# A change to a kernel

A Trainium2 kernel in raw Bass. Each change is traced through the code before it is run; then its result is given, and at the end why.

## The inputs

From the reference program:

~~~python
D_MODEL = 1024
BATCH = 1
SEQ = 256
DEPTH = 2
HEAD_DIM = 64
ROPE_THETA = 10000.0
EPS = 1e-6
SWA_WIDTH = D_MODEL // 2
SWA_Q_HEADS = SWA_WIDTH // HEAD_DIM
SWA_KV_HEADS = SWA_Q_HEADS // 4
SWA_GROUP = SWA_Q_HEADS // SWA_KV_HEADS
WINDOW = 128
BLOCK = 128
DIFF_V_DIM = 2 * HEAD_DIM
DIFF_WIDTH = D_MODEL - SWA_WIDTH
DIFF_HEADS = DIFF_WIDTH // DIFF_V_DIM
MIX_WIDTH = SWA_WIDTH + DIFF_WIDTH
COL_QA = SWA_Q_HEADS * HEAD_DIM
COL_KA = SWA_KV_HEADS * HEAD_DIM
COL_VA = SWA_KV_HEADS * HEAD_DIM
COL_QD = DIFF_HEADS * 2 * HEAD_DIM
COL_KD = DIFF_HEADS * 2 * HEAD_DIM
COL_VD = DIFF_HEADS * DIFF_V_DIM
IN_COLS = COL_QA + COL_KA + COL_VA + COL_QD + COL_KD + COL_VD
SPLITS = [COL_QA, COL_QA + COL_KA, COL_QA + COL_KA + COL_VA,
          COL_QA + COL_KA + COL_VA + COL_QD,
          COL_QA + COL_KA + COL_VA + COL_QD + COL_KD]
D_FF = 3584
N_EXPERTS = 8
TOP_K = 2
MOE_ROWS = 256
N_DENSE = (DEPTH + 1) // 2
N_MOE = DEPTH // 2
N_MOD = 6
def setup_inputs(seed: int = 0) -> dict:
    key = jax.random.key(seed)
    ks = jax.random.split(key, 24)
    f32 = jnp.float32
    nrm = lambda k, shape, s: jax.random.normal(k, shape, f32) * s
    D, F, E = D_MODEL, D_FF, N_EXPERTS
    return {
        "x": nrm(ks[0], (BATCH, SEQ, D), 1.0),
        "c": nrm(ks[1], (BATCH, D), 1.0),
        "positions": jnp.broadcast_to(jnp.arange(SEQ, dtype=jnp.int32)[None, :], (BATCH, SEQ)),
        "ada_w": nrm(ks[2], (DEPTH, D, N_MOD * D), D ** -0.5),
        "ada_b": nrm(ks[3], (DEPTH, N_MOD * D), 0.02),
        "norm_mix_g": 1.0 + nrm(ks[4], (DEPTH, D), 0.02),
        "norm_ffn_g": 1.0 + nrm(ks[5], (DEPTH, D), 0.02),
        "w_in": nrm(ks[6], (DEPTH, D, IN_COLS), D ** -0.5),
        "w_out": nrm(ks[7], (DEPTH, MIX_WIDTH, D), MIX_WIDTH ** -0.5),
        "sink": nrm(ks[8], (DEPTH, SWA_Q_HEADS), 0.5),
        "lam_q1": nrm(ks[9], (DEPTH, HEAD_DIM), 0.1),
        "lam_k1": nrm(ks[10], (DEPTH, HEAD_DIM), 0.1),
        "lam_q2": nrm(ks[11], (DEPTH, HEAD_DIM), 0.1),
        "lam_k2": nrm(ks[12], (DEPTH, HEAD_DIM), 0.1),
        "subln_g": 1.0 + nrm(ks[13], (DEPTH, DIFF_V_DIM), 0.02),
        "ffn_w_gate": nrm(ks[14], (N_DENSE, D, F), D ** -0.5),
        "ffn_w_up": nrm(ks[15], (N_DENSE, D, F), D ** -0.5),
        "ffn_w_down": nrm(ks[16], (N_DENSE, F, D), F ** -0.5),
        "router_w": nrm(ks[17], (N_MOE, D, E), D ** -0.5),
        "moe_w_gate": nrm(ks[18], (N_MOE, E, D, F), D ** -0.5),
        "moe_w_up": nrm(ks[19], (N_MOE, E, D, F), D ** -0.5),
        "moe_w_down": nrm(ks[20], (N_MOE, E, F, D), F ** -0.5),
        "final_g": 1.0 + nrm(ks[21], (D,), 0.02),
    }
def setup_inputs(seed=0):
    import zlib
    import numpy as np
    out = dict(_drawn_inputs(seed))
    spreads = {}
    factors = {'norm_mix_g': 2.72,
     'sink': 64.0,
     'lam_q1': 4.274,
     'lam_q2': 2.974,
     'subln_g': 3.343,
     'final_g': 7.581}
    for name, (base, spread) in spreads.items():
        noise = np.random.default_rng([zlib.crc32(name.encode()), seed]).standard_normal(out[name].shape)
        drawn = base * np.exp(spread * noise) if base else spread * noise
        out[name] = __import__('jax').numpy.asarray(drawn.astype(out[name].dtype))
    for name, factor in factors.items():
        out[name] = (out[name] * factor).astype(out[name].dtype)
    return out
~~~

## The kernel

This version passes the check below. Parts that the changes do not touch are left out, as marked.

~~~python
import collections
import math
from contextlib import ExitStack
import numpy as np
import concourse.bass as bass
from concourse import mybir
ALU = mybir.AluOpType
ACT = mybir.ActivationFunctionType
AX_X = mybir.AxisListType.X
F32 = mybir.dt.float32
F32R = mybir.dt.float32r
I32 = mybir.dt.int32
U32 = mybir.dt.uint32
P = 128
D = 1024
SEQ = 256
DEPTH = 2
NT = SEQ // P
KD = D // P
HEAD = 64
# ... lines 21 to 30 left out
N_EXP = 8
# ... lines 32 to 39 left out
IN_CHUNKS = 5
OUT_CHUNKS = 2
ADA_CHUNKS = 12
RING = 3
SPARE = (RING, RING + 1)
ADA_FIRST = 4
ADA_LATER = [[(layer, n) for n in range(ADA_FIRST, ADA_CHUNKS)] for layer in range(DEPTH)]
ADA_STEP = [0, 1, 2, 3, 4, 5, 6, 7]
ADA_DENSE = [(1, n) for n in range(ADA_FIRST)]
# ... lines 49 to 55 left out
IN_ORDER = [(0, 0), (1, 0), (0, 1), (1, 1)] + [(c, t) for c in range(2, IN_CHUNKS) for t in range(NT)]
IN_BANK = [0, 1, 2, 3, 4, 5, 6, 7, 0, 1]
OUT_ORDER = [(0, 0), (1, 0), (0, 1), (1, 1)]
OUT_BANK = {(0, 0): 2, (1, 0): 4, (0, 1): 3, (1, 1): 5}
# ... lines 60 to 66 left out
NPH = 4
WIDE = (1024, 1024, 1024, 512)
HU = 256
# ... lines 70 to 76 stand in the diff
SLOT_PASSES = ("A", "ABX", "X", "AX", "X", "AB", "A", "A")
GROUPS = ((0,), (1, 2), (3, 4), (5, 6), (7,))
OVER_PASSES = "AB"
# ... lines 80 to 88 left out
MOST = max(GROUP_CAP)
GROUP_AT = [0, max(GROUP_CAP[0::2])]
ROWS_WIDE = GROUP_AT[1] + max(GROUP_CAP[1::2])
UNIT_BANKS = {"A": (0, 1), "B": (2, 3), "X": (4,)}
# ... lines 93 to 110 left out
def chunk_order():
    order = []
    for s, n in STEPS:
        order += [("gu", s, n, i) for i in range(GU_CHUNKS[n])]
        for t, m in ended_by(s, n):
            order += [("down", t, m, i) for i in range(DOWN_CHUNKS[m])]
    return order
def plan_chunks():
    queue, loads, before, plan = list(FIRST_USE), [0] * RAWS, [None] * RAWS, {}
    for g, chunk in enumerate(chunk_order()):
# ... lines 121 to 126 left out
        before[b] = g
    return plan, before[ROWS_BUF]
CHUNK_PLAN, ROWS_FREE = plan_chunks()
N_CHUNKS = len(CHUNK_PLAN)
# ... lines 131 to 142 left out
Signals = collections.namedtuple(
    "Signals", "loaded used silu act turned copied pick gathered rows y stored")
class MainSlot:
    def __init__(self, s):
        j = GROUP_OF[s]
        self.s, self.passes, self.rows_at = s, SLOT_PASSES[s], GROUP_AT[j % 2] + SLOT_BASE[s] - GROUP_BASE[j]
        self.down_at, self.down_free, self.starts = DOWN_AT[s], DOWN_FREE[s], s not in SHARES_BANK
    def at(self, n):
        return STEPS.index((self.s, n)) + 1
    def buffer(self, *chunk):
        return CHUNK_PLAN[(chunk[0], self.s, *chunk[1:])][1]
    def loaded(self, *chunk):
        return 32 * CHUNK_PLAN[(chunk[0], self.s, *chunk[1:])][2]
    def used(self, *chunk):
        return CHUNK_PLAN[(chunk[0], self.s, *chunk[1:])][0] + 1
# ... lines 158 to 171 left out
def tiles_of(n):
    return (1, 0) if n == 2 * DEPTH else (0, 1)
# ... lines 174 to 180 left out
def plan_ring():
    loads, holder, plan = [0] * (RING + 2), [None] * (RING + 2), {}
    def put(name, slot, holds):
        plan[name] = (slot, holder[slot], loads[slot] + 16)
        loads[slot] += 16
        holder[slot] = holds
    def mixer(layer, at):
        for c in range(IN_CHUNKS) if layer else range(2, IN_CHUNKS):
            put(("in", layer, c), (at + c) % RING, ("split", IN_BASE[layer] + 2 * c + 2))
        last = (at + IN_CHUNKS) % RING
        put(("out", layer, 0), last, ("split", OUT_BASE[layer] + 2))
# ... lines 192 to 198 stand in the diff
        put(("ada", 0, n), n % 2, ("ada", n + 1))
    for c in range(2):
        put(("in", 0, c), 2, ("split", 2 * c + 2))
    mixer(0, ADA_FIRST)
# ... lines 203 to 206 left out
    for (of, n), slot in zip(ADA_DENSE, ADA_DENSE_SLOT):
        put(("ada", of, n), slot, ("ada", ADA_CHUNKS * of + n + 1))
# ... lines 209 to 211 left out
def build(nc, x_in, c_in, positions, inv_freq, ada_w, ada_b, mix_g, ffn_g, w_in, w_out, sink,
# ... lines 213 to 215 left out
    with ExitStack() as ctx:
# ... lines 217 to 221 left out
        def place(name, shape, dtype, at=None):
            words = int(np.prod(shape[1:]))
            size = words * 4
            return nc.alloc_sbuf_tensor_at(name, shape, dtype, offset=region(size) if at is None else at)
# ... lines 226 to 233 left out
        spare = {slot: raw[r] for slot, r in zip(SPARE, (3, 5))}
# ... lines 235 to 253 left out
        fing = place("fing", [P, D], F32)
# ... lines 255 to 262 left out
        lamv = place("lamv", [P, 4, DEPTH * HEAD], F32, at + 13312)
        subg = place("subg", [P, DEPTH, P], F32, at + 15360)
# ... lines 265 to 277 left out
        pick = place("pick", [P, NT, MOST], F32, at_pick)
# ... lines 279 to 281 left out
        ident = place("ident", [P, P], F32)
        iota_row = place("iota_row", [P, MOST], F32)
        ones = place("ones", [P, P], F32)
        before = place("before", [P, P], F32)
# ... lines 286 to 294 left out
        sinks = place("sinks", [P, DEPTH * N_WIN], F32)
        negsink = place("negsink", [P, DEPTH * N_WIN], F32)
        lams = place("lams", [P, 2, DEPTH], F32)
        lame = place("lame", [P, 2, DEPTH], F32)
        neglam = place("neglam", [P, DEPTH], F32)
        subgs = place("subgs", [P, DEPTH, P], F32)
# ... lines 301 to 306 stand in the diff
        modc = place("modc", [P, DEPTH, 6, KD], F32)
        A = place("A", [P, DEPTH, 2, KD], F32)
        half_neg = place("half_neg", [P, 8], F32)
# ... lines 310 to 377 left out
        y_rows = nc.dram_tensor("y_rows_of_slots", (OVER_BASE + MAX_OVER * OVER_CAP, D), F32, kind="Internal").ap()
        y_over = y_rows[OVER_BASE:].rearrange("(o p) n -> o p n", p=OVER_CAP)
        assert top[0] <= nc.sbuf_usable_end, top[0]
        ps = ctx.enter_context(nc.psum_tensor("ps", [P, 8, 512], F32))
# ... lines 382 to 392 left out
        ada_used, mod_ready, cols_ps, cols_ready = sem("ada_used"), sem("mod_ready"), sem("cols_ps"), sem("cols_ready")
        gate_mix, gate_ff = sem("gate_mix"), sem("gate_ff")
        sq_done, ms_done, rstd_done, xn_done = sem("sq_done"), sem("ms_done"), sem("rstd_done"), sem("xn_done")
# ... lines 396 to 405 left out
        router_ready, shift_ps, logit_ps = sem("router_ready"), sem("shift_ps"), sem("logit_ps")
        ffn_sq, xt_ps, xt_done = sem("ffn_sq"), sem("xt_ps"), sem("xt_done")
        first_gathered, first_rows = sem("first_gathered"), sem("first_rows")
# ... lines 409 to 417 left out
        main = signals("m_", m_loaded)
# ... lines 419 to 480 left out
        def held(slot):
            return W[:, slot, :] if slot < RING else spare[slot][:]
        def halves(hslot):
            return (Hg[:, hslot, :], Lg[:, hslot, :]) if hslot < 2 else (Hd[:], Ld[:])
        def straight_parts(kind, layer, c):
            base = IN_BASE[layer] + 2 * c + (IN_PARTS if kind == "out" else 0)
            n = PART if kind == "out" or c < IN_CHUNKS - 1 else PART // 2
            i = c + (IN_CHUNKS if kind == "out" else 0)
            hslot = 2 if (kind, c) == ("out", 1) else i % 2
            for h in range(2):
                if hslot == 2:
                    freed = 0
                elif i >= 2:
                    freed = base + h - 3
                elif layer:
# ... lines 496 to 498 left out
                yield base + h, plan[(kind, layer, c)][0], hslot, h * n, n, freed
# ... lines 500 to 507 left out
        def _(sp):
            def free(holder):
                if holder is None:
                    return
                what, value = holder
                if what == "ada":
                    sp.wait_ge(ada_used, value)
                elif what == "parts":
# ... lines 516 to 519 left out
            def load(name, dst, src):
                slot, holder, _ = plan[name]
                free(holder)
                sp.dma_start(dst, src).then_inc(w_loaded[slot], 16)
            def ada(chunks):
                for layer, n in chunks:
                    slot = plan[("ada", layer, n)][0]
                    load(("ada", layer, n), held(slot).rearrange("p (k n) -> p k n", k=2),
# ... lines 528 to 540 left out
            def columns_in(layer):
                for c in range(IN_CHUNKS) if layer else range(2, IN_CHUNKS):
                    n = 512 if c < IN_CHUNKS - 1 else 256
                    slot = plan[("in", layer, c)][0]
                    load(("in", layer, c), W[:, slot, 0:KD * n].rearrange("p (k n) -> p k n", k=KD),
                         in_v[layer, :, :, 512 * c:512 * c + n])
            def columns_out(layer, c):
                slot = plan[("out", layer, c)][0]
                load(("out", layer, c), W[:, slot, :].rearrange("p (k n) -> p k n", k=KD),
                     out_v[layer, :, :, 512 * c:512 * c + 512])
            def mixer(layer):
# ... lines 552 to 557 stand in the diff
                with sp.Fori(0, NB) as j:
                    for c in range(2):
                        value = j * PARTS + (FF_BASE[0] - PARTS + 2 * c + 2)
# ... lines 561 to 573 left out
            def load_chunk(z, sig, e, kind, n, i):
                b = z.buffer(kind, n, i)
                if kind == "gu":
                    per = CH // (2 * WIDE[n])
                    dst = gu_view(raw[b], n)
                    for g, view in enumerate((moe_gate_v, moe_up_v)):
                        src = view[bass.ds(e, 1), :, per * i:per * i + per, 1024 * n:1024 * n + WIDE[n]]
                        sp.dma_start(dst[:, :, g, :], src.rearrange("a p k n -> p (a k) n")).then_inc(
                            sig.loaded[b], 16)
                else:
                    dst = raw[b][:].rearrange("p (j n) -> p j n", n=D)
                    for h in range(2):
                        src = moe_down_v[bass.ds(e, 1), 2 * n + i, :, 2 * h:2 * h + 2, :]
# ... lines 587 to 603 stand in the diff
                    with sp.Fori(0, MAX_OVER) as o:
                        used = sp.value_load(table[0:1, 1, bass.ds(o, 1)], min_val=0, max_val=1)
                        with sp.If(used > 0):
                            e = sp.value_load(table[0:1, 0, bass.ds(o + N_EXP, 1)], min_val=0, max_val=N_EXP - 1)
                            z = OverSlot(o)
                            for p, (kind, n, i) in enumerate(OVER_ORDER):
                                if p < OVER_RING:
                                    sp.wait_ge(main.used, ROWS_FROM)
                                else:
                                    sp.wait_ge(over.used, z.used(*OVER_ORDER[p - OVER_RING]))
                                load_chunk(z, over, e, kind, n, i)
# ... lines 615 to 623 stand in the diff
                        sp.wait_ge(main.stored, STORED[LAST])
                        sp.dma_start(done_mark[0:1, :], inv_freq[0:1, 0:1]).then_inc(y_early, 16)
                    if s not in expert:
# ... lines 627 to 629 left out
                    g, b, _, prior = CHUNK_PLAN[(kind, s, n, i)]
                    if prior is None:
                        first_free(b)
                    else:
                        sp.wait_ge(main.used, prior + 1)
                    load_chunk(MainSlot(s), main, expert[s], kind, n, i)
# ... lines 636 to 646 left out
            sp.wait_ge(ada_used, ADA_CHUNKS)
# ... lines 648 to 651 left out
            for i in range(2 * NT):
                t, cols = tiles_of(2 * DEPTH)[i // 2], slice(512 * (i % 2), 512 * (i % 2) + 512)
# ... lines 654 to 657 left out
        def _(pool):
            pool.memset(ident[:], 0.0).then_inc(setup_done, 1)
            pool.memset(mask[:], 0.0).then_inc(setup_done, 1)
            pool.memset(ones[:], 1.0).then_inc(setup_done, 1)
            pool.memset(half_neg[:], -0.5).then_inc(setup_done, 1)
            pool.wait_ge(setup_done, 4)
            pool.affine_select(out=ident[:], in_=ident[:], compare_op=ALU.not_equal, fill=1.0, base=0,
                               pattern=[[-1, P]], channel_multiplier=1).then_inc(setup_done, 1)
            pool.affine_select(out=before[:], in_=ones[:], compare_op=ALU.is_gt, fill=0.0, base=0,
# ... lines 667 to 677 left out
            pool.affine_select(out=tri[:], in_=ones[:, 0:(N_EXP + 1) * N_EXP].rearrange("p (e n) -> p e n", n=N_EXP),
# ... lines 679 to 693 left out
            for layer in range(DEPTH):
# ... lines 695 to 709 left out
            pool.wait_ge(main.used, ROWS_FREE + 1)
# ... lines 711 to 719 left out
        def _(act):
# ... lines 721 to 814 left out
            def dense():
# ... lines 816 to 853 left out
                def last():
# ... lines 855 to 873 left out
            def silu(sig, z, n):
                a, b = wide_passes(z.passes), 2 if n < NPH - 1 else 1
                act.wait_ge(sig.used, z.used("gu", n, GU_CHUNKS[n] - 1))
# ... lines 877 to 881 left out
                i.then_inc(sig.silu, 1)
            def turned_units(sig, z, n):
                j = 4 if n < NPH - 1 else 2
                act.wait_ge(sig.turned, z.at(n))
# ... lines 886 to 892 left out
                i.then_inc(sig.copied, 1)
            def modulated_rows(sig, count, at, n, banks):
                act.wait_ge(sig.gathered, count)
# ... lines 896 to 898 left out
                a.then_inc(sig.rows, 1)
            def modulated_group(j, banks):
                modulated_rows(main, j, GROUP_AT[j % 2], GROUP_CAP[j], banks)
            def store_rows(sig, z, to):
                act.wait_ge(sig.y, z.s + 1)
                for c in z.passes:
                    r = pass_row(z.passes, c)
                    for h in range(STORES[c]):
                        n, w = PASS_ROWS[c], D // STORES[c]
                        src = ysbX[n * h:n * h + n, :] if c == "X" else ysb[n * h:n * h + n, z.down_at[c][0] - 5, :]
                        act.dma_start(to(r, n, slice(w * h, w * h + w)), src).then_inc(sig.stored, 16)
            def store_main(s):
                store_rows(main, MainSlot(s),
                           lambda r, n, cols: y_rows[SLOT_BASE[s] + r:SLOT_BASE[s] + r + n, cols])
            def step(s, n):
                z = MainSlot(s)
# ... lines 915 to 921 left out
                silu(main, z, n)
                turned_units(main, z, n)
# ... lines 924 to 939 left out
            def experts():
                act.wait_ge(gate_ff, 8 * 16 * DEPTH)
                for k in range(KD):
                    if k % 2 == 0:
                        act.wait_ge(first_gathered, k // 2 + 1)
# ... lines 945 to 976 left out
            act.dma_start(fing[:], final_g.partition_broadcast(P)).then_inc(late_loaded, 16)
# ... lines 978 to 980 left out
                act.dma_start(dst, src).then_inc(bias_loaded, 16)
            attention(0)
# ... lines 983 to 989 stand in the diff
            square(1, 0)
            high_part(FF_BASE[0], plan["dense"], 0, 2)
# ... lines 992 to 1022 left out
        def _(dve):
            step = Count(dve_step)
            def then(instruction):
                dve.wait_ge(dve_step, step.mark(instruction))
# ... lines 1027 to 1032 left out
            def straight(kind, layer, c):
                for q, wslot, hslot, off, n, _ in straight_parts(kind, layer, c):
                    low(q, wslot, hslot, off, n)
            def low_of(kind, layer, c, h):
                low(*list(straight_parts(kind, layer, c))[h][:-1])
# ... lines 1038 to 1058 left out
            def differences():
                dve.wait_ge(consts_loaded, CONSTS)
                for i in range(2):
                    then(dve.tensor_tensor(lamv[:, 2 * i, :], lamv[:, 2 * i, :], lamv[:, 2 * i + 1, :], ALU.mult))
                    last = dve.reduce_sum(lams[:, i, :], lamv[:, 2 * i, :].rearrange("p (l n) -> p l n", l=DEPTH), AX_X)
                last.then_inc(lam_dot, 1)
                dve.wait_ge(lam_exp, 1)
                then(dve.tensor_tensor(neglam[:], lame[:, 1, :], lame[:, 0, :], ALU.subtract))
                for layer in range(DEPTH):
# ... lines 1068 to 1078 left out
            def mod_round(layer, r):
                dve.wait_ge(ada_used, ADA_CHUNKS * layer + 4 * r + 4)
                dve.wait_ge(bias_loaded, 192 if layer else 64)
                bank = 7 if (layer, r) == (1, 0) else 2
                dve.tensor_tensor(modrow[:, r, :], ps[:, bank, :], modrow[:, r, :], ALU.add).then_inc(mod_ready, 1)
            def lead_round(n):
                rows, block, cols = lead_block(n)
                s, a = LEAD[n]
                dve.wait_ge(ada_used, n + 1)
# ... lines 1088 to 1139 left out
            def normal(n, i):
                t = tiles_of(n)[i]
                dve.wait_ge(rstd_done, NT * n + i + 1)
                if n < 4:
                    dve.tensor_scalar(xn[:, t, :], x[:, t, :], rstd[:, t:t + 1], None, ALU.mult).then_inc(xn_done, 1)
                else:
                    for h in range(2):
                        cols = slice(512 * h, 512 * h + 512)
                        dve.scalar_tensor_tensor(out=xn[:, t, cols], in0=x[:, t, cols], scalar=rstd[:, t:t + 1],
                                                 in1=fing[:, cols], op0=ALU.mult, op1=ALU.mult).then_inc(out_ready, 1)
# ... lines 1150 to 1165 left out
            def rope(layer, c, t):
# ... lines 1167 to 1176 left out
                bank = ps[:, IN_BANK[j], :]
                last = None
                for col, heads, tile in ROPE_GROUPS[c]:
# ... lines 1180 to 1191 left out
                    last = dve.tensor_tensor(qk[:, t, tile * P:tile * P + heads * HEAD],
                                             rope_a[:, 0:heads * HEAD], rope_b[:, 0:heads * HEAD], ALU.add)
                    if tile == 4:
                        for h in range(2):
                            at = (tile + 1) * P + (1 - h) * HEAD
                            last = dve.tensor_tensor(qk[:, t, at:at + HEAD], rope_a[:, h * HEAD:h * HEAD + HEAD],
                                                     rope_b[:, h * HEAD:h * HEAD + HEAD], ALU.add)
                for col, n, to in V_GROUPS[c]:
                    last = dve.tensor_copy(v[:, t, to:to + n], bank[:, col:col + n])
                last.then_inc(rope_done, 1)
# ... lines 1202 to 1294 left out
            def dense():
# ... lines 1296 to 1333 left out
                def last():
# ... lines 1335 to 1364 left out
            def picks_of(j):
                then(dve.tensor_scalar(rel[:], dest_f[:], -float(GROUP_BASE[j]), None, ALU.add))
                if j == 1:
                    dve.wait_ge(first_gathered, KD // 2)
                else:
                    dve.wait_ge(main.gathered, j - 1)
                picks(rel, GROUP_CAP[j], then).then_inc(main.pick, 1)
            def gated(sig, z, n):
                a, b = wide_passes(z.passes), 2 if n < NPH - 1 else 1
                dve.wait_ge(sig.silu, z.at(n))
# ... lines 1375 to 1380 left out
                i.then_inc(sig.act, 1)
            def output_rows(sig, z):
                a = wide_passes(z.passes)
                dve.wait_ge(sig.used, z.used("down", NPH - 1, 0))
                if "X" in z.passes:
                    bank, col = z.down_at["X"]
                    i = dve.tensor_tensor(ysbX[:], ps[:, bank, col:col + HU], gateX[:], ALU.mult)
                if a:
                    bank = z.down_at["A"][0]
# ... lines 1390 to 1392 left out
            def output_main(s):
                if s:
                    dve.wait_ge(main.stored, STORED[s])
                output_rows(main, MainSlot(s)).then_inc(main.y, 1)
# ... lines 1397 to 1409 left out
            def overflow():
                any_over = dve.value_load(table[0:1, 1, 0:1], min_val=0, max_val=1)
                with dve.If(any_over > 0):
                    with dve.Fori(0, MAX_OVER) as o:
                        used = dve.value_load(table[0:1, 1, bass.ds(o, 1)], min_val=0, max_val=1)
                        with dve.If(used > 0):
                            z = OverSlot(o)
                            dve.wait_ge(main.gathered, len(GROUPS) - 1)
# ... lines 1418 to 1420 left out
                            picks(over_rel, OVER_CAP, half_picked).then_inc(over.pick, 1)
                            dve.wait_ge(over.pick, o + 1)
# ... lines 1423 to 1426 left out
                            dve.wait_ge(main.stored, STORED[LAST])
# ... lines 1428 to 1430 left out
            def gates_of_rows():
                dve.wait_ge(gate_ff, 8 * 16 * DEPTH)
# ... lines 1433 to 1439 left out
            def experts():
# ... lines 1441 to 1448 left out
                dve.wait_ge(main.used, MainSlot(LAST).used("down", NPH - 1, 0))
# ... lines 1450 to 1456 left out
            def last_slot():
                for i in range(2 * NT):
                    t, h = tiles_of(2 * DEPTH)[i // 2], i % 2
# ... lines 1460 to 1464 left out
                normal(2 * DEPTH, 0)
                last_mean(1)
                normal(2 * DEPTH, 1)
            def last_mean(i):
                t = tiles_of(2 * DEPTH)[i]
# ... lines 1470 to 1482 left out
            def ffn_mean(t):
                dve.wait_ge(ffn_sq, 2 * t + 2)
                dve.tensor_scalar(ms[:, t:t + 1], ssq_half[:, t, 1:2], ssq_half[:, t, 0:1], EPS,
                                  ALU.add, ALU.add).then_inc(ms_done, 1)
            def router():
# ... lines 1488 to 1494 stand in the diff
                then(dve.scalar_tensor_tensor(out=lg[:, t, :], in0=ps[:, LOGIT_BANK[t], 0:N_EXP], scalar=rstd[:, t:t + 1],
                                              in1=shift_logits[:], op0=ALU.mult, op1=ALU.add))
# ... lines 1497 to 1506 left out
            def places():
# ... lines 1508 to 1513 left out
                for t in range(NT):
                    i = dve.tensor_scalar(pick[:, t, 0:n], iota_row[:, 0:n], wtmp[:, t, N_EXP - 1:N_EXP], -1.0,
                                          ALU.subtract, ALU.is_equal)
                i.then_inc(main.pick, 1)
# ... lines 1518 to 1523 left out
            def rows_of_tokens():
# ... lines 1525 to 1532 left out
                then(dve.reduce_sum(order[:], above[:], AX_X))
                then(dve.tensor_tensor(is_rank[:], order[:].unsqueeze(1).broadcast_to(wide),
                                       numbers.unsqueeze(2).broadcast_to(wide), ALU.is_equal))
                for w, of in ((0, cap), (1, first)):
                    then(dve.tensor_tensor(of_rank[:], is_rank[:].rearrange("p r e -> p e r"),
                                           by_rank[:, w, :].unsqueeze(1).broadcast_to(wide), ALU.mult))
                    then(dve.reduce_sum(of[:], of_rank[:], AX_X))
# ... lines 1540 to 1545 left out
                then(dve.reduce_sum(over_at[:], ranked[:], AX_X))
# ... lines 1547 to 1559 left out
                for t in range(NT):
                    i = dve.reduce_sum(dest_f[:, t, :], chosen_row[:, t], AX_X)
# ... lines 1562 to 1564 left out
            def expert_table():
# ... lines 1566 to 1569 left out
                dve.reduce_sum(tabf[:, 0, 0:N_EXP], of_rank[:], AX_X)
# ... lines 1571 to 1578 left out
                then(dve.reduce_sum(tabf[:, 0, N_EXP:N_EXP + MAX_OVER], sel[:], AX_X))
# ... lines 1580 to 1680 left out
            dve.wait_ge(gate_mix, 8 * 16 * DEPTH)
# ... lines 1682 to 1685 left out
            ffn_mean(0)
            mixed(1, 2)
            mod_columns(3)
            router()
            normal(3, 0)
# ... lines 1691 to 1698 stand in the diff
            experts()
            dve.wait_ge(late_loaded, 32)
            last_slot()
        @block.tensor
        def _(pe):
            def ada_chunk(layer, n, bank=2):
                slot, _, loaded = plan[("ada", layer, n)]
                r, q = n // 4, n % 4
                pe.wait_ge(w_loaded[slot], loaded)
                if q == 0 and layer + r:
                    pe.wait_ge(mod_ready, 3 * layer + r)
                for kk in range(2):
                    k = 2 * q + kk
                    for g in range(4):
                        mm = pe.matmul(ps[32 * g:32 * g + 32, bank, :], c_rep[:, k, :],
                                       held(slot)[:, kk * 2048 + g * 512:kk * 2048 + g * 512 + 512],
                                       start=(k == 0), stop=(k == KD - 1))
                mm.then_inc(ada_used, 1)
# ... lines 1717 to 1722 stand in the diff
                pe.wait_ge(w_loaded[slot], loaded)
                if s and a:
                    pe.wait_ge(tr_copied, 2)
                rows = lead_block(n)[0]
                for kk in range(KD):
                    for g in range(4):
                        at = kk * 512 + g * P
                        mm = pe.matmul(rows[32 * g:32 * g + 32, :], c_rep[:, kk, :], W[:, slot, at:at + P],
                                       start=(kk == 0), stop=(kk == KD - 1))
                mm.then_inc(ada_used, 1)
            def lead_columns(n):
# ... lines 1734 to 1738 left out
                pe.transpose(cols, block, ident[:]).then_inc(cols_ps if n == 3 else lead_turned, 1)
            def lead_project(q, units):
# ... lines 1741 to 1744 left out
                for c, t in units:
# ... lines 1746 to 1753 left out
                    elif q == 3:
                        mm.then_inc(lead_ps if t else proj_ps, 1)
            def mod_columns(n):
                pe.wait_ge(mod_ready, (1, 3, 4, 6)[n])
                for _, r, bank in COLUMN_ROUNDS[n]:
                    for i in range(4):
                        mm = pe.transpose(ps[:, bank, i * P:i * P + P], modrow[:, r, i * P:i * P + P], ident[:])
                mm.then_inc(cols_ps, 1)
            def turn_rows_of(n, i):
                t, q = i // 2, i % 2
                pe.wait_ge(xn_done, {0: 0, 2: 2, 3: 4, 5: 6}[n] + t + 1) if n % 3 != 1 else None
                for kk in range(4):
                    at = (4 * q + kk) * P
                    mm = pe.transpose(turned_rows(n, i)[:, kk, :], xn[:, t, at:at + P], ident[:])
# ... lines 1768 to 1775 left out
            def project(kind, layer, c, t, ks=range(KD)):
                n = 3 * layer + (1 if kind == "out" else 0)
                parts = list(straight_parts(kind, layer, c))
                hslot, width = parts[0][2], parts[0][4] // 4
                hi, lo = (h[:, 0:KD * width].rearrange("p (k n) -> p k n", k=KD) for h in halves(hslot))
                bank = OUT_BANK[(c, t)] if kind == "out" else IN_BANK[IN_ORDER.index((c, t))]
                if kind == "in":
# ... lines 1783 to 1786 left out
                for k in ks:
# ... lines 1788 to 1791 left out
                    mm = three(ps[:, bank, 0:width], hTh[:, k, tok], hTl[:, k, tok], hi[:, k, :], lo[:, k, :],
# ... lines 1793 to 1795 left out
                if t == 0 and KD - 1 in ks:
                    mm.then_inc(proj_ps if kind == "in" else wo_ps, 1)
            def attention(layer):
                pe.wait_ge(rope_done, 2 * IN_CHUNKS * (layer + 1))
                for m in range(QK_TILES // 2):
# ... lines 1801 to 1803 left out
                    for h in range(2):
                        for t in range(NT):
                            mm = pe.transpose(ps[:, 2 + m % 2, h * SEQ + t * P:h * SEQ + t * P + P],
                                              qk[:, t, (2 * m + h) * P:(2 * m + h) * P + P], ident[:])
# ... lines 1808 to 1886 left out
            def turn(i, b, one_bank):
# ... lines 1888 to 1890 left out
                for n in range(2):
                    mm = pe.transpose(turn_bank(i, one_bank)[:, n * P:n * P + P], act_sb[:, i % 2, n * P:n * P + P],
                                      ident[:])
                mm.then_inc(at_ps, 1)
            def down(i, ns, b, is_first, is_last=False):
# ... lines 1896 to 1909 left out
                elif is_last and i == 1:
                    mm.then_inc(tile_ps, 1)
            def dense():
# ... lines 1913 to 1923 left out
                def one(b):
# ... lines 1925 to 1942 left out
                def last():
# ... lines 1944 to 1968 left out
                with pe.Fori(0, NB - 2) as j:
                    one(j + 1)
                last()
            def turn_x(i):
                t, q = i // 2, i % 2
                pe.wait_ge(x_mixed, 5 + i)
                for kk in range(4):
                    at = (4 * q + kk) * P
                    mm = pe.transpose(ps[:, i, kk * P:kk * P + P], x[:, t, at:at + P], ident[:])
# ... lines 1978 to 1986 stand in the diff
                    if k % 4 == 0:
                        pe.wait_ge(xt_done, 2 * t + k // 4 + 1)
# ... lines 1989 to 1991 left out
            def positions_of(t):
                pe.wait_ge(chosen_ready, t + 1)
                at = [slice(i * N_EXP, i * N_EXP + N_EXP) for i in range(3)]
                for i, stationary in enumerate(((before, ones, ones), (None, before, ones))[t]):
                    if stationary is not None:
                        mm = pe.matmul(ps[:, 5, at[i]], stationary[:], chosen[:, t, :], start=(t == 0 and i == 0),
# ... lines 1998 to 2013 stand in the diff
                    for t in range(NT):
                        mm = pe.matmul(gathered_at(n, banks, k), xn[:, t, k * P:k * P + P], pick[:, t, 0:n],
                                       start=(t == 0), stop=(t == NT - 1))
                mm.then_inc(sig.gathered, 1)
            def unit_sums(sig, z, n, between=None):
# ... lines 2019 to 2021 left out
                for i in range(GU_CHUNKS[n]):
                    buffer = z.buffer("gu", n, i)
                    pe.wait_ge(sig.loaded[buffer], z.loaded("gu", n, i))
                    if sig is main and (z.s, n) == (0, 0):
                        pe.wait_ge(first_rows, i + 1)
                    weights = gu_view(raw[buffer], n)
                    waited = i > 0 or (n == 0 and (sig is over or z.s == 0))
                    for c, b in parts:
                        bank, r = UNIT_BANKS[c][b], z.rows_at + pass_row(z.passes, c)
                        if not waited and bank in TURN_AT.values():
                            pe.wait_ge(sig.copied, z.at(n) - 1)
# ... lines 2033 to 2036 left out
                        for kk in range(per):
                            k = per * i + kk
                            for q in range(4):
                                g, at32 = q // parts32, r + 32 * (q % parts32)
                                at = w * (groups * b + g)
                                mm = pe.matmul(
                                    ps[32 * q:32 * q + 32, bank, 0:2 * w].rearrange("p (g n) -> p g n", g=2),
# ... lines 2044 to 2049 stand in the diff
                pe.wait_ge(sig.act, z.at(n))
                j = 4 if n < NPH - 1 else 2
                for c in z.passes:
                    for q in range(j // 2 if c == "X" else j):
                        src = m_actX[:, q * P:q * P + P] if c == "X" else (
                            m_act[:, 2 * (c == "B") + q // 2, (q % 2) * P:(q % 2) * P + P])
                        mm = pe.transpose(ps[:, TURN_AT[c], q * P:q * P + P], src, ident[:])
                mm.then_inc(sig.turned, 1)
            def down_sums(sig, z, n):
                pe.wait_ge(sig.copied, z.at(n))
                if n == 0 and z.down_free:
                    pe.wait_ge(main.y, z.down_free)
                if n == NPH - 1 and not z.starts:
                    pe.wait_ge(main.y, z.s)
                for i in range(DOWN_CHUNKS[n]):
                    buffer = z.buffer("down", n, i)
                    pe.wait_ge(sig.loaded[buffer], z.loaded("down", n, i))
                    for c in z.passes:
                        rows = PASS_ROWS[c]
                        w = rows * D // P
                        bank, col = z.down_at[c]
                        for j in range(4):
# ... lines 2072 to 2074 left out
                            elif n < NPH - 1:
# ... lines 2076 to 2078 left out
                            for quarter in range(4):
                                g, half = quarter // (rows // 32), quarter % (rows // 32)
                                mm = pe.matmul(ps[32 * quarter:32 * quarter + 32, bank, col:col + w],
# ... lines 2082 to 2085 left out
                    mm.then_inc(sig.used, 1)
            def step(s, n):
                z, j = MainSlot(s), GROUP_OF[s]
                def next_rows():
                    gather(main, j + 2, GROUP_CAP[j + 1], GATHER_BANKS[j])
                def last_picks():
                    pe.wait_ge(pick_last, 1)
                    for t in range(NT):
                        mm = pe.transpose(ps[:, 2, t * P:t * P + P], pickw[:, t, :], ident[:])
                    mm.then_inc(turned_pick, 1)
                if j and (s, n) == (GROUPS[j][0], 0):
                    pe.wait_ge(main.rows, j)
                ends = n == NPH - 1 and s == GROUPS[j][-1]
                unit_sums(main, z, n, (next_rows if s < LAST else last_picks) if ends else None)
                for t, m in step_before(s, n):
                    down_sums(main, MainSlot(t), m)
                turn_units(main, z, n)
                if n == NPH - 1 and s >= LAST - 1:
                    down_sums(main, z, n)
            def overflow():
                any_over = pe.value_load(table[0:1, 1, 0:1], min_val=0, max_val=1)
                with pe.If(any_over > 0):
                    with pe.Fori(0, MAX_OVER) as o:
                        used = pe.value_load(table[0:1, 1, bass.ds(o, 1)], min_val=0, max_val=1)
                        with pe.If(used > 0):
                            z = OverSlot(o)
                            pe.wait_ge(main.y, LAST)
                            pe.wait_ge(main.rows, len(GROUPS) - 1)
# ... lines 2114 to 2118 left out
                                unit_sums(over, z, n)
                                down_sums(over, z, n - 1)
                                turn_units(over, z, n)
# ... lines 2122 to 2128 stand in the diff
                        overflow()
                    step(s, n)
                pe.wait_ge(pick_copied, 1)
                pe.wait_ge(y_last, 1)
                for i in range(4):
                    t, h = tiles_of(2 * DEPTH)[i // 2], i % 2
# ... lines 2135 to 2139 left out
            pe.transpose(ps[:, 3, 0:VECS], vecrows[:], ident[0:VECS, 0:VECS]).then_inc(vec_ps, 1)
# ... lines 2141 to 2147 left out
            keep(18, 2)
# ... lines 2149 to 2187 left out
            keep(7, 4)
            project("in", 1, 1, 0, range(0, 4))
            pe.wait_ge(cols_ready, 3)
            turn_rows_of(3, 2)
            turn_rows_of(3, 3)
            project("in", 1, 1, 0, range(4, KD))
# ... lines 2194 to 2208 stand in the diff
        "router_w", "moe_w_gate", "moe_w_up", "moe_w_down", "final_g"]
def kernel(**inputs):
    import concourse.bacc as _bacc
# ... lines 2212 to 2216 left out
    for name in _INS:
        a = np.ascontiguousarray(data[name])
        arrays[f"in_{name}_dram"] = a
        args.append(nc.dram_tensor(f"in_{name}_dram", a.shape, mybir.dt.from_np(a.dtype), kind="ExternalInput").ap())
    out = nc.dram_tensor("out_0_dram", (1, SEQ, D), F32, kind="ExternalOutput").ap()
# ... lines 2222 to 2224 left out
~~~

## The check

Each version is built for the chip and then run in the instruction-level simulator with its race detector on. The run must end, and the outputs must be finite and agree with the reference within bounds. A version can fail by a data race, a semaphore race, a deadlock, NaN or inf, wrong values, a read of memory that it has not written, or a refusal by the build. The simulator fills memory that was never written with NaN and refuses most reads of bytes that still belong to an earlier tile.

## Change 1, to the kernel above

~~~diff
--- before.py
+++ after.py
@@ -70,7 +70,8 @@
 GU_CHUNKS = (4, 4, 4, 2)
 DOWN_CHUNKS = (2, 2, 2, 1)
 RAWS = 9
-FIRST_USE = (0, 1, 3, 5, 2, 4, 6, 7, 8)
+EARLY = 2
+FIRST_USE = (5, 0, 1, 3, 2, 4, 6, 7, 8)
 ROWS_BUF = 8
 ROWS_FROM = 147
 SLOT_RANK = (0, 1, 6, 3, 7, 2, 4, 5)
@@ -192,7 +193,7 @@
         for slot in SPARE:
             holder[slot] = ("parts", IN_BASE[layer] + IN_PARTS)
         one, two = (last + 1) % RING, (last + 2) % RING
-        for slot, (of, n) in zip((one, two) + SPARE + (one, two, last, one), ADA_LATER[layer]):
+        for slot, (of, n) in zip((one, two) + SPARE + (one, two, last, SPARE[0]), ADA_LATER[layer]):
             put(("ada", of, n), slot, ("ada", ADA_CHUNKS * of + n + 1))
         put(("out", layer, 1), RING - 1, ("split", OUT_BASE[layer] + 4))
     for n in range(ADA_FIRST):
@@ -301,6 +302,7 @@
         rw = place("rw", [P, KD, N_EXP], F32)
         rwA = place("rwA", [P, KD, N_EXP], F32)
         rwS = place("rwS", [P, KD, N_EXP], F32)
+        rw_shift = place("rw_shift", [P, N_EXP], F32)
         shift_logits = place("shift_logits", [P, N_EXP], F32)
         tri = place("tri", [P, N_EXP + 1, N_EXP], F32)
         by_rank = place("by_rank", [P, 2, N_EXP], F32)
@@ -552,6 +554,8 @@
                 columns_in(layer)
                 columns_out(layer, 0)
                 ada(ADA_LATER[layer])
+                if layer:
+                    early_chunks()
                 columns_out(layer, 1)
             def dense():
                 gate_v, up_v, down_v = dense_v
@@ -587,17 +591,15 @@
                         sp.dma_start(dst[:, 2 * h:2 * h + 2, :], src.rearrange("a p j n -> p (a j) n")).then_inc(
                             sig.loaded[b], 16)
             def first_free(r):
-                if r < 2:
-                    sp.wait_ge(ada_used, 2 * ADA_CHUNKS)
+                if r in (5, 0, 1, 3):
+                    sp.wait_ge(ada_used, ADA_CHUNKS + ADA_FIRST + {5: 4, 0: 5, 1: 6, 3: 8}[r])
                 elif r == 2:
                     sp.wait_ge(hi_done, OUT_BASE[1] + 4)
                     sp.wait_ge(lo_done, OUT_BASE[1] + 4)
                 elif r in (4, 6):
                     sp.wait_ge(parts_used, OUT_BASE[1] + 2)
-                elif r in (7, 8):
+                else:
                     sp.wait_ge(parts_used, OUT_BASE[1] + 4)
-                else:
-                    sp.wait_ge(ada_used, ADA_CHUNKS + ADA_FIRST + 4)
             def overflow():
                 any_over = sp.value_load(table[0:1, 1, 0:1], min_val=0, max_val=1)
                 with sp.If(any_over > 0):
@@ -615,9 +617,13 @@
                             sp.wait_ge(over.used, z.used(*OVER_ORDER[-1]))
                             sp.wait_ge(over.stored, o * 80 + 64)
                             sp.dma_start(over_mark[0:1, :], inv_freq[0:1, 0:1]).then_inc(over.stored, 16)
+            def early_chunks():
+                for kind, s, n, i in chunk_order()[:EARLY]:
+                    first_free(CHUNK_PLAN[(kind, s, n, i)][1])
+                    load_chunk(MainSlot(s), main, N_EXP - 1, kind, n, i)
             def experts():
                 expert = {0: N_EXP - 1}
-                for kind, s, n, i in chunk_order():
+                for kind, s, n, i in chunk_order()[EARLY:]:
                     if (kind, s, n, i) == ("gu", LAST, 0, 0):
                         overflow()
                     if (kind, s, n, i) == ("gu", LAST, 3, 0):
@@ -983,7 +989,7 @@
             straight("out", 0, 1)
             turned_high(1, 2)
             turned_high(1, 3)
-            act.wait_ge(ada_used, ADA_FIRST + 4)
+            act.wait_ge(ada_used, ADA_CHUNKS)
             high_part(FF_BASE[0], plan["dense"], 0, 0)
             high_part(FF_BASE[0], plan["dense"], 0, 1)
             act.wait_ge(late_loaded, 32)
@@ -1488,7 +1494,8 @@
                 dve.wait_ge(late_loaded, 32)
                 for to, by in ((rwA, A[:, 1, 1, :]), (rwS, modc[:, 1, 3, :])):
                     i = dve.tensor_tensor(to[:], rw[:], by.unsqueeze(2).broadcast_to([P, KD, N_EXP]), ALU.mult)
-                i.then_inc(router_ready, 1)
+                then(i)
+                dve.reduce_sum(rw_shift[:], rwS[:].rearrange("p k e -> p e k"), AX_X).then_inc(router_ready, 1)
             def chosen_of(t):
                 dve.wait_ge(logit_ps, t + 1)
                 dve.wait_ge(rstd_done, NT * 3 + t + 1)
@@ -1691,8 +1698,8 @@
             mixed(1, 3)
             dve.wait_ge(shift_ps, 1)
             then(dve.tensor_copy(shift_logits[:], ps[:, 7, 0:N_EXP]))
+            ffn_mean(1)
             chosen_of(0)
-            ffn_mean(1)
             chosen_of(1)
             normal(3, 1)
             places()
@@ -1717,6 +1724,9 @@
             def keep(n, bank):
                 for _ in range(n):
                     pe.matmul(ps[:, bank, 0:P], ident[:], ident[:], start=True, stop=True)
+            def keep_wide(n, bank):
+                for _ in range(n):
+                    pe.matmul(ps[:, bank, 0:2 * P], ident[:], fing[:, 0:2 * P], start=True, stop=True)
             def lead_chunk(n):
                 s, a = LEAD[n]
                 slot, _, loaded = plan[("ada", 0, n)]
@@ -1978,9 +1988,7 @@
                 mm.then_inc(xt_ps, 1)
             def shift_sums():
                 pe.wait_ge(router_ready, 1)
-                for k in range(KD):
-                    mm = pe.matmul(ps[:, 7, 0:N_EXP], ones[:], rwS[:, k, :], start=(k == 0), stop=(k == KD - 1))
-                mm.then_inc(shift_ps, 1)
+                pe.matmul(ps[:, 7, 0:N_EXP], ones[:], rw_shift[:], start=True, stop=True).then_inc(shift_ps, 1)
             def logits(t):
                 tok = slice(t * P, t * P + P)
                 for k in range(KD):
@@ -1998,16 +2006,16 @@
                                        stop=(t == 1 or i == 0), skip_group_check=True)
                 if t:
                     mm.then_inc(pos_ps, 1)
-            def first_gather():
+            def first_gather(i):
                 n = GROUP_CAP[0]
-                pe.wait_ge(xn_done, 2 * (DEPTH + 1) + 2)
-                pe.wait_ge(main.pick, 1)
-                for k in range(KD):
+                if i == 0:
+                    pe.wait_ge(xn_done, 2 * (DEPTH + 1) + 2)
+                    pe.wait_ge(main.pick, 1)
+                for k in (2 * i, 2 * i + 1):
                     for t in range(NT):
                         mm = pe.matmul(first_row(k), xn[:, t, k * P:k * P + P], pick[:, t, 0:n],
                                        start=(t == 0), stop=(t == NT - 1))
-                    if k % 2:
-                        mm.then_inc(first_gathered, 1)
+                mm.then_inc(first_gathered, 1)
             def gather(sig, count, n, banks):
                 pe.wait_ge(sig.pick, count)
                 for k in range(KD):
@@ -2044,6 +2052,8 @@
                                     hX[:, k, at32:at32 + 32], weights[:, kk, :, at:at + w],
                                     start=(k == 0), stop=(k == KD - 1), skip_group_check=True)
                     mm.then_inc(sig.used, 1)
+                    if sig is main and (z.s, n) == (0, 0) and i < 2:
+                        first_gather(i + 2)
                     if i == 0 and between is not None:
                         between()
             def turn_units(sig, z, n):
@@ -2122,7 +2132,8 @@
                             down_sums(over, z, NPH - 1)
                             pe.wait_ge(over.y, o + 1)
             def experts():
-                first_gather()
+                first_gather(0)
+                first_gather(1)
                 for s, n in STEPS:
                     if (s, n) == (LAST, 0):
                         pe.wait_ge(table_ready, 1)
@@ -2194,15 +2205,16 @@
             for c, t in IN_ORDER[2:]:
                 project("in", 1, c, t)
             mixed(1)
+            keep_wide(1, 4)
             shift_sums()
             logits(0)
             turn_x(3)
+            keep_wide(1, 1)
             logits(1)
-            keep(8, 1)
             positions_of(0)
-            keep(6, 1)
+            keep_wide(2, 1)
             positions_of(1)
-            keep(6, 1)
+            keep_wide(2, 1)
             experts()
 _INS = ["x", "c", "positions", "inv_freq", "ada_w", "ada_b", "norm_mix_g", "norm_ffn_g", "w_in", "w_out",
         "sink", "lam_q1", "lam_k1", "lam_q2", "lam_k2", "subln_g", "ffn_w_gate", "ffn_w_up", "ffn_w_down",
~~~

### Trace

1. Hunks, in order.
   - `FIRST_USE` starts 5,0,1,3 instead of 0,1,3,5, and `EARLY = 2` is added.
   - `plan_ring`: the eighth later ada chunk moves from slot `one` to `SPARE[0]` (slot 3, `raw[3]`).
   - New SBUF tensor `rw_shift` [P,8].
   - SP: `early_chunks()` in the layer-1 mixer, new `first_free` thresholds, and `experts` skips the first two chunks.
   - ACT: the wait before the dense high parts goes from `ada_used` 8 to 12.
   - DVE: a reduction of `rwS` over k, and `ffn_mean(1)` ahead of `chosen_of(0)`.
   - PE: `keep_wide` reads `fing` and writes banks 4 and 1. `shift_sums` becomes one matmul. `first_gather` is split, with halves 2 and 3 inside `unit_sums`.

2. Ring, layer 0. `mixer(0, 4)` gives last = (4+5)%3 = 0, one = 1, two = 2. Chunks n=4..11 sit in slots 1,2,3,4,1,2,0,3. Chunk 11 in slot 3 takes the holder of n=6, `("ada", 7)`, so the load waits for `ada_used` 7 and its own count is 32. `put` computes both; SP's `load` reads the first from `plan` and `ada_chunk` the second. `out 1` in slot 2 still follows n=9.

3. Who reuses `raw[3]` in layer 0? The spares wait for the input parts, and ACT waited for `ada_used` 8 (n=7 read) before `high_part(FF_BASE[0], ..., 0, 0)`, so they appear to overlay half-buffer 0. With n=11 in slot 3 the needed value is 12, which is the new `ADA_CHUNKS`. Could ACT hang? `turned_high(1, ...)` precedes it; PE's `mod_columns(1)` waits for `mod_ready` 3, and the third round waits for `ada_used` 0+8+4 = 12. That value is reached without ACT's dense work. The DVE low part's wait is left out; a low part needs the high part first.

4. Ring, layer 1. `ada_used` is 16 after `ADA_DENSE`, and n=4..11 give 17..24. Slots are one, two, 3, 4, one, two, last, 3. Slot 4 (`raw[5]`) is finished at 20 = 16+4; slot one at 21, two at 22, slot 3 at 24. The table `{5: 4, 0: 5, 1: 6, 3: 8}` matches if one = 0 and two = 1, that is last = 2. The layer-1 starting `at` is left out. Slot 2 last holding `out 1` agrees with `r == 2` waiting on the splits at `OUT_BASE[1] + 4`.

5. Does `early_chunks` block SP? All eight ada loads are issued before it. It waits for 20, then 21. The next load, `out 1` in slot 2, has to wait for n=10 (23) under that layout anyway. PE reaches 21 with loads already issued, so there is no cycle. The increment is on a matmul, and matmuls complete in program order by the Trainium skill's page "TensorE: Matmul & The Clock Gate", so the weights were read.

6. Early loads: `chunk_order()[:2]` is gu 0,0,0 and 0,0,1, in buffers 5 and 0. Each has two DMAs, 32 on `main.loaded[b]`, equal to the first `loaded()` value. `experts` continues from `[EARLY:]`, so nothing is loaded twice. Expert 7 is an integer, as in `expert = {0: N_EXP - 1}`. `first_free`'s `else` now catches only 7 and 8, since 5, 0, 1, 3, 2, 4, 6 are named. The permutation leaves positions of 2,4,6,7,8 alone, and `ROWS_FREE` is computed.

7. Router. `then(i)` waits for `rwS` to land before `reduce_sum(rw_shift)`, which closes the same-engine read-after-write. The view "p e k" puts k innermost, giving [P,8]. `router_ready` still gets one increment, after `rwA` too. PE computes ones.T @ rw_shift, the same sum as eight matmuls, in bank 7 with `start=True`. All operands are F32 in SBUF.

8. `ffn_mean(1)` waits for `ffn_sq` 4. Can that depend on `chosen_of(0)`? It needs tile 1 of x, finished by `mixed(1, 3)`, already on DVE before it. On PE, `chosen_of` only feeds `positions_of`, after `logits(1)`. It writes column 1 of `ms`, and `chosen_of(0)` uses column 0 of `rstd`. The ACT lines producing `ffn_sq` are left out.

9. `keep_wide` reads `fing`, filled by an ACT-queue DMA. Is PE ordered behind it at the first use, before `router_ready`? ACT runs `act.wait_ge(late_loaded, 32)` and then `high_part(FF_BASE[0], ..., 0, 2)`, whose output PE must consume in the dense phase. A chain therefore exists, long before. `fing` is finite and nothing reads the product.

10. Bank 4: `OUT_BANK[(1,0)] = 4`, second in `OUT_ORDER`, read by DVE's second mix. `turn_x(1)` waits for `x_mixed` 6, which covers two mixes, and has to precede `logits(0)`; since only `turn_x(3)` follows `mixed(1)` in the printed list, `turn_x(1)` is inside it. The read is done. Could `mod_columns(3)` hold unread columns there? `COLUMN_ROUNDS` is left out, so this stays a residual risk.

11. Bank 1: `turn_x(1)` wrote it, and `logits(0)` waits at k=4 for `xt_done` 2, so it was copied. `LOGIT_BANK` cannot be 1, since the old `keep(8, 1)` ran after `logits(1)` with no wait on DVE's reads. Positions use bank 5.

12. Gather split. Calls 0 and 1 do k=0..3 and raise `first_gathered` to 2. Chunk 0 waits for `first_rows` 1, then call 2 gives 3; chunk 1 waits for 2, then call 3 gives 4; chunk 2 waits for 3 and chunk 3 for 4. No wait precedes its producer. DVE's `picks_of(1)` waits for `KD // 2` = 4 before overwriting `pick`, so late readers are covered.

13. Would calls 2 and 3 disturb open sums in banks 0 and 1 (pass A)? `first_row` is left out, yet the old code could start chunk 0 in those banks after only `first_rows` 1 while rows of k=4..7 were unread, so those rows must lie elsewhere. ACT already read one pair while PE wrote the later ones, so pairs needed separate banks before too. A `start` clears only its own bank.

14. `rw_shift` adds 32 bytes before any padding; the total cannot be formed.

15. Weighing: the riskiest new access is the early DMA into `raw[0]` at `ada_used` 21, closed by the threshold with slot one = 0, and next the bank 4 filler, closed by `turn_x(1)`'s wait. Both have a small hidden part. No printed line leads to a fault, so the run is expected to finish with correct values.

Verdict before the run: it passes the check (chance of passing: 84 in 100).

### Result

The version passed the check. It also gave the right result on a Trainium2 chip.

## Why change 1 passed

A near version failed with a data race:

~~~text
PsumBankConflict: PSUM bank conflict (core 0): PE WRITE(ps) and the earlier Activation READ(ps) both use PSUM bank 1, partitions 0-31, and nothing orders them: the earlier instruction is Activation instruction #308 and engine PE is only synchronized with Activation instructions through #307.
Prior Instruction I-2571 : ACT Activation wait:S[xt_ps]>=2 out=[dt.float32@xT_97_set+1024:[[2048, 128], [256, 4], [1, 128]]] in=[dt.float32@ps_set+512:[[4096, 128], [1, 512]], 0, 1, 0] func=ActivationFunctionType.Copy  update:S[xt_done]++1
[cut]
~~~

From that version to this one:

~~~diff
--- before.py
+++ after.py
@@ -2206,5 +2206,5 @@
                 project("in", 1, c, t)
             mixed(1)
-            keep_wide(1, 1)
+            keep_wide(1, 4)
             shift_sums()
             logits(0)
~~~

The tightest place is the filler matmul between `mixed(1)` and `shift_sums()`. In the near version it was `keep_wide(1, 1)`. The message names a PE write and ACT instruction #308, which waits for `xt_ps` 2 and reads `ps_set+512`, one row of 512 words in: bank 1, the output of `turn_x(1)`. PE was synchronized with ACT only through #307, so nothing ordered the overwrite behind that copy.

The rule comes from the message and from the Trainium skill's page on PSUM: two engines may not touch one bank and quadrant unless something orders them.

`keep_wide(1, 4)` moves that write to bank 4. The projection sum that bank 4 held before is the one of `OUT_BANK[(1, 0)]`. `turn_x(1)` waits for `x_mixed` 6, which covers the second layer-1 mix, so that read is over; the message shows that `turn_x(1)` had been issued by then. The later `keep_wide(1, 1)` comes after `logits(0)`, which at k=4 waits for `xt_done` 0+1+1 = 2, the increment #308 itself makes. Whether `mod_columns(3)` uses bank 4 hangs on `COLUMN_ROUNDS`, which is left out; the simulator pass reports no conflict there.

The trace in hindsight. Steps 10 and 11 decided it: bank 4 is free through `x_mixed` 6, and bank 1 is free only after the `xt_done` 2 wait in `logits(0)`. The near version's message confirms the second. Step 4 rests on the left-out layer-1 start and buffer layout, step 8 on left-out ACT lines, step 9 on an inferred PE wait after `late_loaded`, step 10 on `COLUMN_ROUNDS`, and step 13 on an inference about `first_row`. The result shows no race in the simulator for these, and the chip run gave the right result. Step 15 ranked the early load into `raw[0]` above the bank 4 filler; the near failure shows the filler was the sharper place.

To carry over. When a filler matmul is added or moved, find each other engine's last access to its PSUM bank, read or write, and the wait, earlier on PE, that covers that access; a wait that comes only in the next helper does not protect it.
